# A change to a kernel

A Trainium2 kernel in Tile. Each change is traced through the code before it is run; then its result is given, and at the end why.

## The inputs

From the reference program:

~~~python
D_MODEL = 1024
BATCH = 1
SEQ = 256
DEPTH = 2
GRID_W = 64
CTX_LEN = 256
A_HEADS = 8
A_KV_HEADS = 2
A_HEAD_DIM = 64
A_WINDOW = 128
A_BLOCK = 128
ROPE_BASE = 10000.0
B_HEADS = 4
B_DK = 128
B_DV = 128
C_HEADS = 4
C_DK = 96
C_DV = 192
C_GATE_RANK = 16
C_GATE_TAU = 16.0
D_GROUPS = 4
D_GROUP_DIM = 64
CHUNK = 64
N_EXPERTS = 16
N_GROUPS = 4
E_PER_GROUP = N_EXPERTS // N_GROUPS
TOP_K = 2
D_FF = 512
N_EVEN = (DEPTH + 1) // 2
N_ODD = DEPTH // 2
A_Q = A_HEADS * A_HEAD_DIM
A_KV = A_KV_HEADS * A_HEAD_DIM
B_KW = B_HEADS * B_DK
B_VW = B_HEADS * B_DV
C_KW = C_HEADS * C_DK
C_VW = C_HEADS * C_DV
D_W = D_GROUPS * D_GROUP_DIM
IN_EVEN = A_Q + 2 * A_KV + 3 * B_KW + 2 * B_VW
MIX_EVEN = A_Q + B_VW
IN_ODD = 2 * C_KW + 2 * C_VW + 2 * C_GATE_RANK + D_W
MIX_ODD = C_VW + D_W
DEEPNORM_ALPHA = (2 * DEPTH) ** 0.25
DEEPNORM_BETA = (8 * DEPTH) ** -0.25
LN_EPS = 1e-5
NEG = -1e30
kernel_name = "hybrid_dit_swa_hgrn2_gla_fnet_moe"
_drawn_inputs = setup_inputs
def setup_inputs(seed: int = 0) -> dict:
    key = jax.random.key(seed)
    ks = jax.random.split(key, 24)
    f32 = jnp.float32
    D = D_MODEL
    def nrm(k, shape, scale):
        return jax.random.normal(k, shape, f32) * scale
    return {
        'x': nrm(ks[0], (BATCH, SEQ, D), 1.0),
        'c': nrm(ks[1], (BATCH, D), 1.0),
        'ctx': nrm(ks[2], (BATCH, CTX_LEN, D), 1.0),
        'c_ctx': nrm(ks[3], (D,), 1.0),
        'w_ada': nrm(ks[4], (DEPTH, D, 6 * D), 0.5 * D ** -0.5),
        'b_ada': nrm(ks[5], (DEPTH, 6 * D), 0.02),
        'ln_g': 1.0 + nrm(ks[6], (DEPTH, 2, D), 0.02),
        'ln_b': nrm(ks[7], (DEPTH, 2, D), 0.02),
        'w_in_even': nrm(ks[8], (N_EVEN, D, IN_EVEN), D ** -0.5),
        'attn_sink': nrm(ks[9], (N_EVEN, A_HEADS), 0.5),
        'hgrn_lb_logits': nrm(ks[10], (2, N_EVEN + 1, B_KW), 0.5),
        'hgrn_norm': 1.0 + nrm(ks[11], (N_EVEN, B_VW), 0.02),
        'w_out_even': nrm(ks[12], (N_EVEN, MIX_EVEN, D), DEEPNORM_BETA * MIX_EVEN ** -0.5),
        'w_in_odd': nrm(ks[13], (N_ODD, D, IN_ODD), D ** -0.5),
        'gla_gate_w': nrm(ks[14], (N_ODD, 2, C_GATE_RANK, C_KW), C_GATE_RANK ** -0.5),
        'gla_gate_b': nrm(ks[15], (N_ODD, 2, C_KW), 0.5),
        'gla_norm': 1.0 + nrm(ks[16], (N_ODD, C_VW), 0.02),
        'w_out_odd': nrm(ks[17], (N_ODD, MIX_ODD, D), DEEPNORM_BETA * MIX_ODD ** -0.5),
        'w_router': nrm(ks[18], (D, N_EXPERTS), D ** -0.5),
        'b_router': nrm(ks[19], (N_EXPERTS,), 0.01),
        'w_expert_gate': nrm(ks[20], (DEPTH, N_EXPERTS, D, D_FF), D ** -0.5),
        'w_expert_up': nrm(ks[21], (DEPTH, N_EXPERTS, D, D_FF), D ** -0.5),
        'w_expert_down': nrm(ks[22], (DEPTH, N_EXPERTS, D_FF, D), DEEPNORM_BETA * D_FF ** -0.5),
    }
def setup_inputs(seed=0):
    import zlib
    import numpy as np
    out = dict(_drawn_inputs(seed))
    spreads = {}
    factors = {'ctx': 3.476,
     'c_ctx': 2.684,
     'b_ada': 2.959,
     'attn_sink': 8.0,
     'hgrn_lb_logits': 3.048,
     'hgrn_norm': 33.391,
     'gla_gate_w': 5.016,
     'gla_gate_b': 3.971,
     'gla_norm': 45.571}
    for name, (base, spread) in spreads.items():
        noise = np.random.default_rng([zlib.crc32(name.encode()), seed]).standard_normal(out[name].shape)
        drawn = base * np.exp(spread * noise) if base else spread * noise
        out[name] = __import__('jax').numpy.asarray(drawn.astype(out[name].dtype))
    for name, factor in factors.items():
        out[name] = (out[name] * factor).astype(out[name].dtype)
    return out
~~~

## The kernel

This version passes the check below. Parts that the changes do not touch are left out, as marked.

~~~python
from contextlib import ExitStack
import numpy as np
import concourse.bass as bass
import concourse.tile as tile
from concourse import mybir
from concourse._compat import with_exitstack
FP = mybir.dt.float32
BF = mybir.dt.bfloat16
I32 = mybir.dt.int32
AF = mybir.ActivationFunctionType
OP = mybir.AluOpType
AX = mybir.AxisListType
PSUM = bass.MemoryType.PSUM
DRAM = bass.MemoryType.DRAM
D = 1024
NE = 16
ALPHA = float(4 ** 0.25)
EPS = 1e-5
BIG = 65536.0
NW = 3
NX = 4
def _consts():
    cols = {}
    parts = []
    off = 0
    def add(name, a):
        nonlocal off
        a = np.asarray(a, np.float32)
        b = np.zeros((128, a.shape[1]), np.float32)
        b[: a.shape[0]] = a
        cols[name] = (off, a.shape[1])
        off += a.shape[1]
        parts.append(b)
    p = np.arange(128)
    add("ident", np.eye(128))
# ... lines 36 to 46 left out
    for i in range(128):
        q = i % 32
        perm[i + 16 if q < 16 else i - 16, i] = 1
    add("perm", perm)
    t = np.arange(256)
# ... lines 52 to 54 left out
    for i in range(128):
        d = i % 64
        pos = (t // 64 if d < 32 else t % 64).astype(np.float32)
        ang = (pos * inv[d % 16]).astype(np.float32)
        cos[i] = np.cos(ang.astype(np.float64))
        sin[i] = np.sin(ang.astype(np.float64)) * (-1 if d % 32 < 16 else 1)
    add("cos", cos)
    add("sin", sin)
# ... lines 63 to 65 left out
    same = (a // 64) == (b // 64)
# ... lines 67 to 99 left out
    for g in range(2):
        s = slice(64 * g, 64 * g + 64)
        cd[s, s] = np.cos(ph) / 128
        sd[s, s] = -np.sin(ph) / 128
    base = np.concatenate(parts, 1)
    dftc = np.concatenate([dft, cd, sd], 1).astype(np.float32)
    return base, cols, dftc
_CST, _COL, _DFT = _consts()
@with_exitstack
def hybrid_dit_kernel(ctx: ExitStack, tc: tile.TileContext, *aps, dbg=None, stop=99):
    nc = tc.nc
    (x, c, ctxin, c_ctx, w_ada, b_ada, ln_g, ln_b, w_in_even, attn_sink, lbl, hgrn_norm, w_out_even,
     w_in_odd, gla_gate_w, gla_gate_b, gla_norm, w_out_odd, w_router, b_router,
     w_gate, w_up, w_down, cst_d, dft_d, out) = aps
    dbg = dbg or {}
    def dump(name, ap):
        if name in dbg:
            nc.gpsimd.dma_start(dbg[name], ap)
    cp = ctx.enter_context(tc.tile_pool(name="cp", bufs=1))
    wp = ctx.enter_context(tc.tile_pool(name="wp", bufs=NW))
    mm = ctx.enter_context(tc.tile_pool(name="mm", bufs=4, space=PSUM))
    tr = ctx.enter_context(tc.tile_pool(name="tr", bufs=2, space=PSUM))
    ac = ctx.enter_context(tc.tile_pool(name="ac", bufs=2, space=PSUM))
    dr = ctx.enter_context(tc.tile_pool(name="dr", bufs=1, space=DRAM))
    def mmt():
        return mm.tile([128, 512], FP, name="mm", tag="mm")
    def trt():
        return tr.tile([128, 512], FP, name="tr", tag="tr")
    def act(t_):
        return ac.tile([128, 512], FP, name="ac", tag="ac")
    cst = cp.tile([128, _CST.shape[1]], FP, name="cst")
    nc.scalar.dma_start(cst, cst_d)
    def C(name, rows=128):
        o, n = _COL[name]
        return cst[:rows, o:o + n]
    ident = C("ident")
    u32 = mybir.dt.uint32
    h = cp.tile([128, 4, D], FP, name="h")
    nc.scalar.dma_start(h[:, 2:4, :], x[0].rearrange("(b p) n -> p b n", p=128))
    nc.gpsimd.dma_start(h[:, 0:2, :], ctxin[0].rearrange("(b p) n -> p b n", p=128))
    def load_w(src, k, n, pool=wp):
        w = pool.tile([128, k, n], FP, name="w", tag="w")
        nc.sync.dma_start(w, src.rearrange("(k p) n -> p k n", p=128))
        return w
    small = ctx.enter_context(tc.tile_pool(name="small", bufs=2))
    cc = cp.tile([16, 128], FP, name="cc")
# ... lines 146 to 148 left out
    sT = cp.tile([128, 8, 32], FP, name="sT")
# ... lines 150 to 153 left out
    bada = cp.tile([12, 2, 512], FP, name="bada")
    nc.gpsimd.dma_start(bada, b_ada.rearrange("l (j n) -> j l n", n=512))
    cols = cp.tile([128, 2, 4, 8, 2], FP, name="cols")
    adap = ctx.enter_context(tc.tile_pool(name="adap", bufs=2))
    def ada_part(l, j):
        w = load_w(w_ada[l][:, j * 512:(j + 1) * 512], 8, 512)
        ps = mmt()
        nc.tensor.matmul(ps[0:32, :], C("e12", 12)[:, j * 32:(j + 1) * 32], bada[:, l, :],
                         start=True, stop=False, skip_group_check=True)
        for k in range(8):
            g = k % 4
            nc.tensor.matmul(ps[32 * g:32 * g + 32, :], sT[:, k, :], w[:, k, :],
                             start=(k < 4 and g > 0), stop=k >= 4, skip_group_check=True,
                             tile_position=(0, 32 * g))
        sb = adap.tile([128, 512], FP, name="adas", tag="adas")
        nc.scalar.copy(sb, ps)
        return sb
    def ada_col(l, j, slot, add1):
        sb = ada_part(l, j)
        ps = trt()
        for f in range(4):
            nc.tensor.matmul(ps[:, 2 * f:2 * f + 2], sb[:, f * 128:(f + 1) * 128], C("sel2"), start=True, stop=True,
                             skip_group_check=True)
        o = cols[:, l, slot, (j % 2) * 4:(j % 2) * 4 + 4, :]
        nc.vector.tensor_scalar(o, ps[:, 0:8].rearrange("p (f r) -> p f r", r=2), float(add1), None, op0=OP.add)
    def ada_row(l, j, dsts, add1=0.0):
        sb = ada_part(l, j)
        hh = (j % 2) * 512
        for name, dst in dsts:
            ps = mmt()
            nc.tensor.matmul(ps, C(name), sb, start=True, stop=True)
            if add1:
                nc.vector.tensor_scalar(dst[:, hh:hh + 512], ps, float(add1), None, op0=OP.add)
            else:
                nc.vector.tensor_copy(dst[:, hh:hh + 512], ps)
    def rstd_of(dst, var, n):
        v = small.tile([128, n], FP, name="v", tag="rs_v")
        y = small.tile([128, n], FP, name="y", tag="rs_y")
        t = small.tile([128, n], FP, name="t", tag="rs_t")
        nc.vector.tensor_scalar(v, var, EPS, None, op0=OP.add)
        nc.scalar.activation(y, v, AF.Ln)
        nc.scalar.activation(y, y, AF.Exp, scale=-0.5)
        nc.vector.tensor_tensor(t, y, y, op=OP.mult)
        nc.vector.tensor_tensor(t, t, v, op=OP.mult)
        nc.vector.tensor_scalar(t, t, -0.5, 1.5, op0=OP.mult, op1=OP.add)
        nc.vector.tensor_tensor(dst, y, t, op=OP.mult)
    def ln_stats(blks):
        n = len(blks)
        mv = small.tile([128, n, 2], FP, name="mv", tag="mv")
        rs = small.tile([128, n], FP, name="rs", tag="rs")
        for i, b in enumerate(blks):
            st = small.tile([128, 2, 6], FP, name="st", tag="st")
            nc.vector.bn_stats(st[:, 0, :], h[:, b, 0:512])
            nc.vector.bn_stats(st[:, 1, :], h[:, b, 512:1024])
            nc.vector.bn_aggr(mv[:, i, :], st)
        rstd_of(rs, mv[:, :, 1], n)
        return mv, rs
    tmpp = ctx.enter_context(tc.tile_pool(name="tmpp", bufs=2))
    def transposed_u(l, blks, uT, pool):
        mv, rs = ln_stats(blks)
        n = len(blks)
        xn = pool.tile([128, 4, D], FP, name="xn", tag="mix")
# ... lines 216 to 226 left out
    def row_bcast(dst, src_row):
        nc.gpsimd.dma_start(dst[0:1, :], src_row)
        nc.gpsimd.partition_broadcast(dst, dst[0:1, :])
    def ln_affine(blks, gt, bt):
        mv, rs = ln_stats(blks)
        for i, b in enumerate(blks):
            nc.vector.scalar_tensor_tensor(h[:, b, :], h[:, b, :], mv[:, i, 0:1], gt, op0=OP.subtract, op1=OP.mult)
            nc.vector.scalar_tensor_tensor(h[:, b, :], h[:, b, :], rs[:, i:i + 1], bt, op0=OP.mult, op1=OP.add)
    def out_proj(l, mixT, wos, blks, tokoff, gtiles):
        for b in blks:
            gt = gtiles[0] if b < 2 else gtiles[1]
            for n in range(2):
                ps = mmt()
                for k in range(8):
                    s = b * 128 - tokoff
                    nc.tensor.matmul(ps, mixT[:, k, s:s + 128], wos[n][:, k, :], start=k == 0, stop=k == 7)
                tm = tmpp.tile([128, 512], FP, name="opt", tag="opt")
                nc.vector.tensor_tensor(tm, ps, gt[:, n * 512:(n + 1) * 512], op=OP.mult)
                hs = h[:, b, n * 512:(n + 1) * 512]
                nc.vector.scalar_tensor_tensor(hs, hs, ALPHA, tm, op0=OP.mult, op1=OP.add)
    def chunk_att(at, kt, qq, nb, d):
        ap = mmt()
        av = ap.rearrange("p (b t) -> p b t", b=4)
        msk = C("ub" if d else "uf").bitcast(u32)
        rng = []
        for i in range(4):
            ps, c0 = i * 32, (i // 2) * 64
            if (i % 2 == 0) != (d == 1):
                rng.append((ps, c0, c0 + 64))
            else:
                rng.append((ps, ps, ps + 32))
        for b in range(nb):
            for ps, lo, hi in rng:
                nc.tensor.matmul(av[ps:ps + 32, b, lo:hi], kt[:, b, ps:ps + 32], qq[:, b, 1, lo:hi], start=True,
                                 stop=True, skip_group_check=True, tile_position=(0, ps))
        for ps, lo, hi in rng:
            nc.vector.copy_predicated(at[ps:ps + 32, :, lo:hi],
                                      msk[ps:ps + 32, None, lo:hi].to_broadcast([32, nb, hi - lo]),
                                      av[ps:ps + 32, 0:nb, lo:hi])
    def mixer0():
# ... lines 267 to 270 left out
        with ExitStack() as ms:
            m0 = ms.enter_context(tc.tile_pool(name="m0", bufs=1))
            lb = m0.tile([128, 2, 512], FP, name="lb")
            with tc.tile_pool(name="lbp", bufs=1) as lbp:
                lr = lbp.tile([1, 2, 2, 512], FP, name="lr")
                nc.gpsimd.dma_start(lr, lbl.rearrange("(o d) i n -> o d i n", o=1))
                lm = lbp.tile([1, 2, 512], FP, name="lm")
# ... lines 278 to 286 left out
            m1 = msa.enter_context(tc.tile_pool(name="m1", bufs=1))
            m2 = msa.enter_context(tc.tile_pool(name="m2", bufs=2))
            uT = m1.tile([128, 8, 512], FP, name="uT")
            transposed_u(0, [0, 1, 2, 3], uT, m0)
            dump("uT0", uT)
            if stop < 1:
                return
            win = w_in_even[0]
            def wl(o, n):
                return load_w(win[:, o:o + n], 8, n)
            mixT = m0.tile([128, 8, 512], FP, name="mixT", tag="mix")
            qT = m1.tile([128, 4, 512], FP, name="qT")
            kT = m1.tile([128, 512], FP, name="kT")
            v = m1.tile([128, 4, 128], FP, name="v")
            w = wl(0, 512)
            for g in range(4):
                ps = mmt()
                for k in range(8):
                    for kv in range(2):
                        o = kv * 256 + g * 64
                        nc.tensor.matmul(ps[kv * 64:kv * 64 + 64, :], w[:, k, o:o + 64], uT[:, k, :], start=k == 0,
                                         stop=k == 7, skip_group_check=True, tile_position=(0, kv * 64))
                nc.scalar.mul(qT[:, g, :], ps, 0.125)
            w = wl(512, 256)
# ... lines 311 to 320 left out
            for i in range(5):
                t = kT[:, 256:512] if i == 0 else qT[:, i - 1, 256:512]
                ps = trt()
                nc.tensor.matmul(ps[:, 0:256], C("perm"), t, start=True, stop=True)
                r = m2.tile([128, 256], FP, name="rot", tag="rot")
# ... lines 326 to 330 left out
            sg = m0.tile([128, 2, 4, 512], FP, name="sg")
# ... lines 332 to 338 left out
            hqT = m0.tile([128, 4, 512], FP, name="hqT")
# ... lines 340 to 345 left out
            hi = m0.tile([128, 4, 512], FP, name="hi")
# ... lines 347 to 352 left out
            gate = m0.tile([128, 4, 512], FP, name="gate")
            gnb = m0.tile([128, 512], FP, name="gnb")
# ... lines 355 to 362 left out
            mk = m1.tile([128, 2, 128], BF, name="mk")
            nc.vector.tensor_copy(mk[:, 0, :], C("band0"))
            nc.vector.tensor_copy(mk[:, 1, :], C("band1"))
            idb = m1.tile([128, 128], BF, name="idb")
            nc.vector.tensor_copy(idb, ident)
            snk = m1.tile([128, 8], FP, name="snk")
            row_bcast(snk, attn_sink[0:1, :])
            for b in range(4):
                nk = 2 if b < 2 else 4
                W = nk * 128
                nm = m2.tile([128, 8], FP, name="nm", tag="nm")
                ssum = m2.tile([128, 8], FP, name="ssum", tag="ssum")
                es = m2.tile([128, 8], FP, name="es", tag="es")
                ops = act(0)
                for kv in range(2):
                    pr = slice(kv * 64, kv * 64 + 64)
                    pts = []
                    P = m2.tile([128, 4, 512], FP, name="P", tag="P", bufs=1)
                    for g in range(4):
                        hh = kv * 4 + g
                        sp = mmt()
                        nc.tensor.matmul(sp[:, 0:W], qT[pr, g, b * 128:(b + 1) * 128], kT[pr, 0:W], start=True,
                                         stop=b < 2, skip_group_check=True)
                        if b >= 2:
                            o = 384 if b == 2 else 256
                            nc.tensor.matmul(sp[:, o:o + 128], idb, mk[:, b - 2, :], start=False, stop=True,
                                             skip_group_check=True)
                        nc.vector.tensor_reduce(nm[:, hh:hh + 1], sp[:, 0:W], axis=AX.X, op=OP.max)
                        nc.vector.tensor_scalar(nm[:, hh:hh + 1], nm[:, hh:hh + 1], snk[:, hh:hh + 1], -1.0,
                                                op0=OP.max, op1=OP.mult)
                        nc.scalar.activation(P[:, g, 0:W], sp[:, 0:W], AF.Exp, bias=nm[:, hh:hh + 1],
                                             accum_out=ssum[:, hh:hh + 1])
                    hs = slice(kv * 4, kv * 4 + 4)
                    nc.vector.tensor_tensor(es[:, hs], snk[:, hs], nm[:, hs], op=OP.add)
                    nc.scalar.activation(es[:, hs], es[:, hs], AF.Exp)
                    nc.vector.tensor_tensor(ssum[:, hs], ssum[:, hs], es[:, hs], op=OP.add)
                    nc.vector.reciprocal(ssum[:, hs], ssum[:, hs])
                    dg = m2.tile([128, 4, 128], FP, name="dg", tag="dg")
                    for g in range(4):
                        nc.vector.tensor_scalar(dg[:, g, :], ident, ssum[:, kv * 4 + g:kv * 4 + g + 1], None,
                                                op0=OP.mult)
                    for kb in range(nk):
                        pt = trt()
                        for g in range(4):
                            nc.tensor.matmul(pt[:, g * 128:(g + 1) * 128], P[:, g, kb * 128:(kb + 1) * 128],
                                             dg[:, g, :], start=True, stop=True, skip_group_check=True)
                        pts_ = m2.tile([128, 512], FP, name="pts", tag="pts", bufs=3)
                        if kb % 2:
                            nc.scalar.copy(pts_, pt)
                        else:
                            nc.vector.tensor_copy(pts_, pt)
                        nc.tensor.matmul(ops[pr, :], v[:, kb, pr], pts_, start=kb == 0, stop=kb == nk - 1,
                                         skip_group_check=True, tile_position=(0, kv * 64))
                nc.vector.tensor_copy(mixT[:, 0:4, b * 128:(b + 1) * 128], ops.rearrange("p (g q) -> p g q", g=4))
            dump("attT", mixT[:, 0:4, :])
            if stop < 2:
                return
            msa.close()
            m2 = ms.enter_context(tc.tile_pool(name="m4", bufs=2))
            for hd in range(4):
                hc = slice(hd * 128, hd * 128 + 128)
                ops = act(0)
                qh = []
                ats = []
                Ss = []
                for d in range(2):
                    s_ = sg[:, d, :, hc]
                    f = m2.tile([128, 4, 128], FP, name="f", tag="f")
# ... lines 431 to 433 left out
                    kk = m2.tile([128, 4, 128], FP, name="kk", tag="kk")
                    nc.vector.tensor_scalar(kk, f, -1.0, 1.0, op0=OP.mult, op1=OP.add)
                    nc.scalar.activation(f, f, AF.Ln)
                    gp = mmt()
                    nc.tensor.matmul(gp, C("gb" if d else "gf"), f, start=True, stop=True)
                    kh = m2.tile([128, 4, 128], FP, name="kh", tag="kh")
                    nc.scalar.activation(kh, gp.rearrange("p (b n) -> p b n", b=4), AF.Exp)
                    nc.vector.tensor_tensor(kh, kh, kk, op=OP.mult)
                    qq = m2.tile([128, 4, 2, 128], FP, name="qq", tag="qq")
                    dec = m2.tile([128, 8], FP, name="dec", tag="dec")
                    kt = m2.tile([128, 4, 128], FP, name="kt", tag="kt")
                    uo = _COL["ub" if d else "uf"][0]
                    for hb in range(2):
                        bp = mmt()
# ... lines 448 to 451 left out
                        e1 = m2.tile([128, 2, 2, 128], FP, name="e1", tag="e1")
                        nc.scalar.activation(e1, bv, AF.Exp)
                        e2 = m2.tile([128, 2, 128], FP, name="e2", tag="e2")
# ... lines 455 to 465 left out
                    at = m2.tile([128, 4, 128], FP, name="at", tag="at")
                    nc.gpsimd.memset(at, 0.0)
                    chunk_att(at, kt, qq, 4, d)
                    S = m2.tile([128, 7, 128], FP, name="S", tag="S")
# ... lines 470 to 487 left out
                for b in range(4):
# ... lines 489 to 492 left out
                    for d in range(2):
                        S, order = Ss[d]
                        for hf in range(2):
# ... lines 496 to 498 left out
                            nc.tensor.matmul(ops[hf * 64:hf * 64 + 64, b * 128:(b + 1) * 128],
                                             qh[d][:, b, 0, hf * 64:hf * 64 + 64], S[:, n - 1, :], start=False,
                                             stop=True, skip_group_check=True, tile_position=(0, hf * 64))
                sq = m2.tile([128, 4, 128], FP, name="sq", tag="sq", bufs=1)
                ssq = small.tile([128, 4], FP, name="ssq", tag="ssq")
# ... lines 504 to 507 left out
                rr = small.tile([128, 4], FP, name="rr", tag="rr")
                rstd_of(rr, ssq, 4)
                og = m2.tile([128, 4, 128], FP, name="og", tag="og")
# ... lines 511 to 517 left out
            if stop < 3:
                return
            g1x = m0.tile([128, D], FP, name="g1x", tag="hqT")
            g1c = m0.tile([128, D], FP, name="g1c", tag="hi")
# ... lines 522 to 524 left out
            for n in range(2):
                wt = wp.tile([128, 8, 512], FP, name="w", tag="w")
                src = w_out_even[0][:, n * 512:(n + 1) * 512]
                for kv in range(2):
                    nc.sync.dma_start(wt[kv * 64:kv * 64 + 64, 0:4, :],
                                      src[kv * 256:(kv + 1) * 256, :].rearrange("(g d) n -> d g n", d=64))
                nc.sync.dma_start(wt[:, 4:8, :], src[512:1024, :].rearrange("(k p) n -> p k n", p=128))
                wos.append(wt)
            out_proj(0, mixT, wos, [0, 1, 2, 3], 0, (g1c, g1x))
            dump("h_r1", h)
    def mixer1():
# ... lines 536 to 539 left out
        with ExitStack() as ms:
            m1 = ms.enter_context(tc.tile_pool(name="n1", bufs=1))
            msa = ms.enter_context(ExitStack())
            ma = msa.enter_context(tc.tile_pool(name="na", bufs=1))
            uT = ma.tile([128, 8, 512], FP, name="uT")
            transposed_u(1, [0, 1, 2, 3], uT, ma)
            win = w_in_odd[0]
            def wl(o, n):
                return load_w(win[:, o:o + n], 8, n)
            mixT = m1.tile([128, 8, 256], FP, name="mixT1", tag="mix")
            qT = m1.tile([96, 4, 256], FP, name="qT1")
# ... lines 551 to 557 left out
            kk = m1.tile([128, 4, 384], FP, name="kk1")
# ... lines 559 to 565 left out
            v = m1.tile([128, 4, 768], FP, name="v1")
            rT = m1.tile([33, 512], FP, name="rT")
            nc.vector.memset(rT[32:33, :], 1.0)
            w = wl(768, 384)
            w2 = wl(1152, 416)
            ps = mmt()
            for k in range(8):
                nc.tensor.matmul(ps[0:32, :], w2[:, k, 384:416], uT[:, k, :], start=k == 0, stop=k == 7)
            nc.scalar.copy(rT[0:32, :], ps[0:32, :])
            for i, ww in enumerate((w, w2)):
                for b in range(4):
                    ps = mmt()
# ... lines 578 to 581 left out
            gate = m1.tile([128, 2, 768], FP, name="gate1")
            gnb = m1.tile([128, 768], FP, name="gnb1")
            row_bcast(gnb, gla_norm[0:1, :])
            z = m1.tile([128, 2, 256], FP, name="z1")
            for i in range(2):
                w = wl(1568 + 512 * i, 512)
                for b in range(2):
# ... lines 589 to 592 left out
                    if i == 0:
                        nc.scalar.activation(gate[:, b, 0:512], ps, AF.Silu)
                    else:
                        nc.scalar.activation(gate[:, b, 512:768], ps[:, 0:256], AF.Silu)
                        nc.scalar.copy(z[:, b, :], ps[:, 256:512])
# ... lines 598 to 600 left out
            m2 = ms.enter_context(tc.tile_pool(name="n2", bufs=2))
            gw = m1.tile([33, 2, 384], FP, name="gw")
# ... lines 603 to 606 left out
            lf = m1.tile([128, 2, 4, 384], FP, name="lf")
            for d in range(2):
                for b in range(4):
                    ps = mmt()
                    nc.tensor.matmul(ps[:, 0:384], rT[:, b * 128:(b + 1) * 128], gw[:, d, :], start=True, stop=True)
                    t = m2.tile([128, 384], FP, name="zt", tag="zt")
# ... lines 613 to 617 left out
            IT = 1.0 / 16
            dft = m2.tile([128, _DFT.shape[1]], FP, name="dft", bufs=1)
            nc.gpsimd.dma_start(dft, dft_d)
            for fc in range(2):
# ... lines 622 to 625 left out
                bb = m2.tile([128, 512], FP, name="bb", tag="bb")
# ... lines 627 to 631 left out
            og = m1.tile([128, 2, 768], FP, name="og1")
            for hd in range(4):
                kc = slice(hd * 96, hd * 96 + 96)
                vc = slice(hd * 192, hd * 192 + 192)
                ops = act(0)
                ktp = trt()
# ... lines 638 to 640 left out
                for d in range(2):
                    gp = mmt()
                    nc.tensor.matmul(gp[:, 0:384], C("gb" if d else "gf"), lf[:, d, :, kc], start=True, stop=True)
                    kh = m2.tile([128, 4, 96], FP, name="kh1", tag="kh")
                    nc.scalar.activation(kh, gp[:, 0:384].rearrange("p (b n) -> p b n", b=4), AF.Exp, scale=IT)
                    nc.vector.tensor_tensor(kh, kh, kk[:, :, kc], op=OP.mult)
                    qq = m2.tile([96, 2, 2, 128], FP, name="qq1", tag="qq")
                    dec = m2.tile([96, 8], FP, name="dec1", tag="dec")
                    kt = m2.tile([96, 2, 128], FP, name="kt1", tag="kt")
                    uo = _COL["ub" if d else "uf"][0]
                    bp = mmt()
                    for i in range(2):
                        nc.tensor.matmul(bp[0:96, i * 256:(i + 1) * 256], lf[:, d, 2 + i, kc], cst[:, uo:uo + 256],
                                         start=True, stop=True, skip_group_check=True)
                    dpp = trt()
                    for b in range(4):
                        nc.tensor.matmul(dpp[0:96, 2 * b:2 * b + 2], lf[:, d, b, kc], C("ind"), start=True, stop=True,
                                         skip_group_check=True)
                    nc.scalar.activation(dec, dpp[0:96, 0:8], AF.Exp, scale=IT)
                    bv = bp[0:96, :].rearrange("p (b r t) -> p b r t", b=2, r=2)
                    e1 = m2.tile([96, 2, 2, 128], FP, name="e11", tag="e1")
                    nc.scalar.activation(e1, bv, AF.Exp, scale=IT)
                    e2 = m2.tile([96, 2, 128], FP, name="e21", tag="e2")
# ... lines 664 to 668 left out
                    at = m2.tile([128, 2, 128], FP, name="at1", tag="at")
                    nc.gpsimd.memset(at, 0.0)
                    chunk_att(at, kt, qq, 2, d)
                    S = m2.tile([96, 7, 192], FP, name="S1", tag="S")
                    order = [0, 1, 2, 3, 4, 5, 6, 7] if d == 0 else [3, 2, 1, 0, 7, 6, 5, 4]
                    for n in range(7):
                        ch = order[n]
                        b, hf = ch // 2, ch % 2
                        rs_ = slice(hf * 64, hf * 64 + 64)
                        if n % 2 == 0:
                            dp = mmt()
                        dps = dp[0:96, (n % 2) * 192:(n % 2 + 1) * 192]
                        nc.tensor.matmul(dps, kh[rs_, b, :], v[rs_, b, vc], start=True, stop=True,
                                         skip_group_check=True)
                        if n == 0:
                            nc.vector.tensor_copy(S[:, 0, :], dps)
                        else:
                            nc.vector.scalar_tensor_tensor(S[:, n, :], S[:, n - 1, :], dec[:, ch:ch + 1], dps,
                                                           op0=OP.mult, op1=OP.add)
                    qh.append(qq)
                    ats.append(at)
                    Ss.append((S, order))
                for b in range(2):
                    bs = slice(b * 192, b * 192 + 192)
                    for d in range(2):
                        nc.tensor.matmul(ops[:, bs], ats[d][:, b, :], v[:, 2 + b, vc], start=d == 0, stop=False,
                                         skip_group_check=True)
                    for d in range(2):
                        S, order = Ss[d]
                        for hf in range(2):
                            n = order.index((2 + b) * 2 + hf)
                            nc.tensor.matmul(ops[hf * 64:hf * 64 + 64, bs], qh[d][:, b, 0, hf * 64:hf * 64 + 64],
                                             S[:, n - 1, :], start=False, stop=True, skip_group_check=True,
                                             tile_position=(0, hf * 64))
                sq = m2.tile([128, 2, 192], FP, name="sq1", tag="sq")
                ssq = small.tile([128, 2], FP, name="ssq1", tag="ssq")
# ... lines 705 to 708 left out
                rr = small.tile([128, 2], FP, name="rr1", tag="rr")
# ... lines 710 to 719 left out
            g1x = m1.tile([128, D], FP, name="g1x1", tag="g1x1")
# ... lines 721 to 725 left out
    def moe(l, blks, g2t):
        NB = len(blks)
        NT = NB * 128
        b0 = blks[0]
        with ExitStack() as ms:
            ep = ms.enter_context(tc.tile_pool(name=f"ep{l}", bufs=1))
            er = ms.enter_context(ExitStack())
            e1p = er.enter_context(tc.tile_pool(name=f"e1p{l}", bufs=1))
            e2p = er.enter_context(tc.tile_pool(name=f"e2p{l}", bufs=2))
            wctr = [0]
            def load_x(src, k, n):
                wctr[0] += 1
                return load_w(src, k, n, wp if wctr[0] % 3 == 0 else wx)
            sc = [None, None]
            sh = [None, None]
            need = [1, 0] if l == 0 else [0]
            for r in need:
                sc[r] = e1p.tile([128, D], FP, name=f"sc{r}")
                sh[r] = e1p.tile([128, D], FP, name=f"sh{r}")
# ... lines 745 to 749 left out
            u_d = dr.tile([NT, D], FP, name=f"u_d{l}")
            y_d = dr.tile([2 * NT, D], FP, name=f"y_d{l}")
            uT = e1p.tile([128, 8, 512], FP, name="uTm")
            mv, rs = ln_stats(blks)
            for i, b in enumerate(blks):
                r = 1 if b < 2 else 0
                u = e2p.tile([128, D], FP, name="u", tag="yk")
                nc.vector.scalar_tensor_tensor(u, h[:, b, :], mv[:, i, 0:1], sc[r], op0=OP.subtract, op1=OP.mult)
# ... lines 758 to 766 left out
            wr = e1p.tile([128, 8, 32], FP, name="wr")
            nc.vector.memset(wr, 0.0)
            nc.gpsimd.dma_start(wr[:, :, 0:16], w_router.rearrange("(k p) e -> p k e", p=128))
            brb = e1p.tile([128, 16], FP, name="brb")
            row_bcast(brb, b_router.rearrange("(o e) -> o e", o=1))
            ps = mmt()
            for k in range(8):
                g = k % 4
                nc.tensor.matmul(ps[32 * g:32 * g + 32, 0:NT], wr[:, k, :], uT[:, k, 0:NT], start=k < 4, stop=k >= 4,
                                 skip_group_check=True, tile_position=(0, 32 * g))
            lT = e1p.tile([128, 512], FP, name="lT")
            nc.scalar.copy(lT[:, 0:NT], ps[:, 0:NT])
            ps = trt()
            for i in range(NB):
                nc.tensor.matmul(ps[:, i * 16:(i + 1) * 16], lT[:, i * 128:(i + 1) * 128], C("sel16"), start=True,
                                 stop=True, skip_group_check=True)
            S3 = [128, NB, 16]
            def T3(n, nm_):
                return e1p.tile([128, NB, n], FP, name=nm_)
            def bc(ap, n):
                return ap.to_broadcast([128, NB, n])
            lg = T3(16, "lg")
            mx = T3(1, "mx")
# ... lines 790 to 801 left out
            hi_ = e1p.tile([128, NB * 4, 2], FP, name="hi_")
            lo_ = e1p.tile([128, NB * 4, 2], FP, name="lo_")
# ... lines 804 to 814 left out
            def first_max(val, rev, n, oh):
                nc.vector.tensor_reduce(mx, val, axis=AX.X, op=OP.max)
                nc.vector.tensor_tensor(oh, val, bc(mx, n), op=OP.is_equal)
                nc.vector.tensor_tensor(oh, oh, C(rev)[:, None, :].to_broadcast([128, NB, n]), op=OP.mult)
                nc.vector.tensor_reduce(mx, oh, axis=AX.X, op=OP.max)
                nc.vector.tensor_tensor(oh, oh, bc(mx, n), op=OP.is_equal)
# ... lines 821 to 831 left out
            pw = ep.tile([128, 2, NB], FP, name="pw")
# ... lines 833 to 838 left out
            sw = e1p.tile([128, NB], FP, name="sw")
# ... lines 840 to 843 left out
            A = T3(16, "A")
            nc.vector.tensor_tensor(A, oh[0], oh[1], op=OP.add)
            Ap = e1p.tile([128, NB + 1, 16], FP, name="Ap")
# ... lines 847 to 851 left out
            nc.tensor.matmul(ps[:, 0:NB * 16], C("ones"), Ap[:, 0:NB, :], start=False, stop=True)
            nc.tensor.matmul(ps[:, 128:144], C("ones"), Ap[:, NB, :], start=True, stop=True, skip_group_check=True)
            cnt = e1p.tile([1, 16], FP, name="cnt")
            nc.vector.tensor_copy(cnt, ps[0:1, 128:144])
            cni = ep.tile([1, 2, 16], I32, name="cni")
            nc.vector.tensor_copy(cni[:, 0, :], cnt)
            nb4 = e1p.tile([1, 4, 16], FP, name="nb4")
# ... lines 859 to 864 left out
            R = [T3(128, "R0"), T3(128, "R1")]
            Cm = [e1p.tile([128, NB, 16, 4], FP, name=f"Cm{i}") for i in range(2)]
            rk = e1p.tile([128, 2, NB], FP, name="rk")
            rj = e1p.tile([128, 2, NB], FP, name="rj")
# ... lines 869 to 871 left out
            for i in range(2):
# ... lines 873 to 883 left out
                tk = e1p.tile([128, NB], FP, name=f"tk{i}")
# ... lines 885 to 893 left out
            dsf = e1p.tile([128, 64], FP, name="dsf")
            srf = e1p.tile([128, 64], FP, name="srf")
            idd = ep.tile([128, 64], I32, name="idd")
            ids = ep.tile([128, 64], I32, name="ids")
# ... lines 898 to 901 left out
            nc.vector.tensor_tensor(dsf, dsf, srf, op=OP.add)
            nc.vector.tensor_copy(ids, dsf)
            dump(f"idd{l}", idd)
            er.close()
            e1p = ms.enter_context(tc.tile_pool(name=f"e3p{l}", bufs=1))
            e2p = ms.enter_context(tc.tile_pool(name=f"e4p{l}", bufs=2))
            es = ms.enter_context(ExitStack())
            wx = es.enter_context(tc.tile_pool(name=f"wx{l}", bufs=NX))
            wctr = [0]
            def load_x(src, k, n):
                wctr[0] += 1
                return load_w(src, k, n, wp if wctr[0] % (NW + NX) < NW else wx)
            xg = [e1p.tile([128, D], FP, name=f"xg{i}") for i in range(3)]
            yg = [e1p.tile([128, D], FP, name=f"yg{i}") for i in range(2)]
            for t in xg + yg:
                nc.gpsimd.memset(t, 0.0)
            def gather(t, col):
                nc.gpsimd.indirect_dma_start(out=t, out_offset=None, in_=u_d[:, :],
                                             in_offset=bass.IndirectOffsetOnAxis(ap=col, axis=0),
                                             bounds_check=NT - 1, oob_is_err=False)
            def scatter(ys, dcol):
                nc.gpsimd.indirect_dma_start(out=y_d[:, :],
                                             out_offset=bass.IndirectOffsetOnAxis(ap=dcol, axis=0),
                                             in_=ys, in_offset=None, bounds_check=2 * NT - 1, oob_is_err=False)
            def xpose(xt):
                xT = e2p.tile([128, 8, 128], FP, name="xT", tag="xT")
                for q in range(2):
                    xp = trt()
                    for k in range(4):
                        kk = q * 4 + k
                        nc.tensor.transpose(xp[:, k * 128:(k + 1) * 128], xt[:, kk * 128:(kk + 1) * 128], ident)
                    (nc.vector.tensor_copy if q else nc.scalar.copy)(xT[:, q * 4:q * 4 + 4, :],
                                                                    xp.rearrange("p (k t) -> p k t", k=4))
                return xT
            def block(xT, ws, ys, j):
                w1, w3, w2 = ws
                ts = slice(j * 64, j * 64 + 64)
                hp = mmt()
                for k in range(8):
                    nc.tensor.matmul(hp[0:64, :], xT[:, k, ts], w1[:, k, :], start=k == 0, stop=k == 7,
                                     skip_group_check=True, tile_position=(0, 0))
                    nc.tensor.matmul(hp[64:128, :], xT[:, k, ts], w3[:, k, :], start=k == 0, stop=k == 7,
                                     skip_group_check=True, tile_position=(0, 64))
                hs = e2p.tile([64, 512], FP, name="hs", tag="hs")
                nc.scalar.activation(hs, hp[0:64, :], AF.Silu)
                nc.vector.tensor_tensor(hs, hs, hp[64:128, :], op=OP.mult)
                tp = trt()
                for k in range(4):
                    nc.tensor.transpose(tp[:, k * 64:(k + 1) * 64], hs[:, k * 128:(k + 1) * 128], ident[0:64, 0:64])
                hT = e2p.tile([128, 4, 64], FP, name="hT", tag="hT")
                nc.vector.tensor_copy(hT, tp[:, 0:256].rearrange("p (k t) -> p k t", k=4))
                yp = mmt()
                for k in range(4):
                    for n in range(2):
                        nc.tensor.matmul(yp[n * 64:n * 64 + 64, :], hT[:, k, :], w2[:, k, n * 512:(n + 1) * 512],
                                         start=k == 0, stop=k == 3, skip_group_check=True, tile_position=(0, n * 64))
                nc.scalar.copy(ys[ts, 0:512], yp[0:64, :])
                nc.vector.tensor_copy(ys[ts, 512:1024], yp[64:128, :])
            dcx = e1p.tile([128, 2], I32, name="dcx")
            for e in range(NE):
                ws = (load_x(w_gate[l, e], 8, 512), load_x(w_up[l, e], 8, 512), load_x(w_down[l, e], 4, 1024))
                xt, ys = xg[e % 2], yg[e % 2]
                gather(xt, ids[:, e * 4:e * 4 + 1])
                xT = xpose(xt)
                block(xT, ws, ys, 0)
                cv = nc.values_load(cni[0:1, 0, e:e + 1], min_val=0, max_val=NT)
                with tc.If(cv > 64):
                    block(xT, ws, ys, 1)
                    nb = nc.values_load(cni[0:1, 1, e:e + 1], min_val=0, max_val=4)
                    with tc.For_i(1, nb, 1) as jv:
                        nc.vector.tensor_copy(dcx[:, 0:1], ids[:, bass.ds(jv + e * 4, 1)])
                        nc.vector.tensor_copy(dcx[:, 1:2], idd[:, bass.ds(jv + e * 4, 1)])
                        yx = e2p.tile([128, D], FP, name="yx", tag="yx", bufs=1)
                        gather(xg[2], dcx[:, 0:1])
                        xT2 = xpose(xg[2])
                        block(xT2, ws, yx, 0)
                        block(xT2, ws, yx, 1)
                        scatter(yx, dcx[:, 1:2])
                scatter(ys, idd[:, e * 4:e * 4 + 1])
            es.close()
            e2p = ms.enter_context(tc.tile_pool(name=f"e5p{l}", bufs=2))
            for i, b in enumerate(blks):
                yk = e2p.tile([128, 2, D], FP, name="yk", tag="yk")
                for k in range(2):
                    nc.sync.dma_start(yk[:, k, :], y_d[k * NT + i * 128:k * NT + (i + 1) * 128, :])
                nc.vector.tensor_scalar(yk[:, 0, :], yk[:, 0, :], pw[:, 0, i:i + 1], None, op0=OP.mult)
                nc.vector.scalar_tensor_tensor(yk[:, 0, :], yk[:, 1, :], pw[:, 1, i:i + 1], yk[:, 0, :], op0=OP.mult,
                                               op1=OP.add)
                gt = g2t[0] if b < 2 else g2t[1]
                nc.vector.tensor_tensor(yk[:, 0, :], yk[:, 0, :], gt, op=OP.mult)
                nc.vector.scalar_tensor_tensor(h[:, b, :], h[:, b, :], ALPHA, yk[:, 0, :], op0=OP.mult, op1=OP.add)
        dump(f"h_r2{l}", h)
    def post_ln(l, i, blks):
        with tc.tile_pool(name=f"lnp{l}{i}", bufs=1) as lnp:
            gt = lnp.tile([128, D], FP, name="lng", tag="lng")
            bt = lnp.tile([128, D], FP, name="lnb", tag="lnb")
            row_bcast(gt, ln_g[l, i:i + 1, :])
            row_bcast(bt, ln_b[l, i:i + 1, :])
            ln_affine(blks, gt, bt)
    def finish():
        nc.sync.dma_start(out[0].rearrange("(b p) n -> p b n", p=128), h[:, 2:4, :])
    mixer0()
    if stop < 4:
        return finish()
    post_ln(0, 0, [0, 1, 2, 3])
    dump("h_l0a", h)
    with tc.tile_pool(name="g2p0", bufs=1) as g2p:
        g2x = g2p.tile([128, D], FP, name="g2x")
        g2c = g2p.tile([128, D], FP, name="g2c")
# ... lines 1011 to 1015 left out
    if stop < 5:
        return finish()
    mixer1()
    post_ln(1, 0, [2, 3])
    dump("h_l1a", h)
    with tc.tile_pool(name="g2p1", bufs=1) as g2p:
        g2x = g2p.tile([128, D], FP, name="g2x1")
# ... lines 1023 to 1027 left out
_INS = ['x', 'c', 'ctx', 'c_ctx', 'w_ada', 'b_ada', 'ln_g', 'ln_b', 'w_in_even', 'attn_sink', 'hgrn_lb_logits',
        'hgrn_norm', 'w_out_even', 'w_in_odd', 'gla_gate_w', 'gla_gate_b', 'gla_norm', 'w_out_odd', 'w_router',
        'b_router', 'w_expert_gate', 'w_expert_up', 'w_expert_down']
def kernel(**inputs):
# ... lines 1032 to 1036 left out
    for name, a in feed:
        arrays[f"in_{name}_dram"] = a
        args.append(nc.dram_tensor(f"in_{name}_dram", a.shape, mybir.dt.from_np(a.dtype), kind="ExternalInput").ap())
    args.append(nc.dram_tensor("out_0_dram", (1, 256, 1024), FP, kind="ExternalOutput").ap())
    with tile.TileContext(nc) as tc:
        hybrid_dit_kernel(tc, *args)
    r = _run(nc, [arrays], core_ids=[0])
    return r.results[0]["out_0_dram"]
~~~

## The check

Each version is built for the chip and then run in the instruction-level simulator with its race detector on. The run must end, and the outputs must be finite and agree with the reference within bounds. A version can fail by a data race, a semaphore race, a deadlock, NaN or inf, wrong values, a read of memory that it has not written, or a refusal by the build. The simulator fills memory that was never written with NaN and refuses most reads of bytes that still belong to an earlier tile. Tile gives a tile its slot at its first write; tiles of one tag take their slots in the order in which the code first writes them, while other ready work may be reordered; a deadlock over slots is found when the kernel is built.

## Change 1, to the kernel above

~~~diff
--- before.py
+++ after.py
@@ -18,7 +18,7 @@
 EPS = 1e-5
 BIG = 65536.0
 NW = 3
-NX = 4
+NX = 3
 def _consts():
     cols = {}
     parts = []
@@ -913,7 +913,9 @@
                 return load_w(src, k, n, wp if wctr[0] % (NW + NX) < NW else wx)
             xg = [e1p.tile([128, D], FP, name=f"xg{i}") for i in range(3)]
             yg = [e1p.tile([128, D], FP, name=f"yg{i}") for i in range(2)]
-            for t in xg + yg:
+            xo = e1p.tile([128, D], FP, name="xo")
+            yo = e1p.tile([128, D], FP, name="yo")
+            for t in xg + yg + [xo]:
                 nc.gpsimd.memset(t, 0.0)
             def gather(t, col):
                 nc.gpsimd.indirect_dma_start(out=t, out_offset=None, in_=u_d[:, :],
@@ -923,8 +925,8 @@
                 nc.gpsimd.indirect_dma_start(out=y_d[:, :],
                                              out_offset=bass.IndirectOffsetOnAxis(ap=dcol, axis=0),
                                              in_=ys, in_offset=None, bounds_check=2 * NT - 1, oob_is_err=False)
-            def xpose(xt):
-                xT = e2p.tile([128, 8, 128], FP, name="xT", tag="xT")
+            def xpose(xt, tag="xT"):
+                xT = e2p.tile([128, 8, 128], FP, name="xT", tag=tag, bufs=2 if tag == "xT" else 1)
                 for q in range(2):
                     xp = trt()
                     for k in range(4):
@@ -933,18 +935,21 @@
                     (nc.vector.tensor_copy if q else nc.scalar.copy)(xT[:, q * 4:q * 4 + 4, :],
                                                                     xp.rearrange("p (k t) -> p k t", k=4))
                 return xT
-            def block(xT, ws, ys, j):
-                w1, w3, w2 = ws
+            def up(xT, ws, j):
                 ts = slice(j * 64, j * 64 + 64)
                 hp = mmt()
                 for k in range(8):
-                    nc.tensor.matmul(hp[0:64, :], xT[:, k, ts], w1[:, k, :], start=k == 0, stop=k == 7,
-                                     skip_group_check=True, tile_position=(0, 0))
-                    nc.tensor.matmul(hp[64:128, :], xT[:, k, ts], w3[:, k, :], start=k == 0, stop=k == 7,
-                                     skip_group_check=True, tile_position=(0, 64))
+                    for i in range(2):
+                        nc.tensor.matmul(hp[i * 64:i * 64 + 64, :], xT[:, k, ts], ws[i][:, k, :], start=k == 0,
+                                         stop=k == 7, skip_group_check=True, tile_position=(0, i * 64))
+                return hp
+            def mid(hp):
                 hs = e2p.tile([64, 512], FP, name="hs", tag="hs")
                 nc.scalar.activation(hs, hp[0:64, :], AF.Silu)
                 nc.vector.tensor_tensor(hs, hs, hp[64:128, :], op=OP.mult)
+                return hs
+            def down(hs, ws, ys, j):
+                ts = slice(j * 64, j * 64 + 64)
                 tp = trt()
                 for k in range(4):
                     nc.tensor.transpose(tp[:, k * 64:(k + 1) * 64], hs[:, k * 128:(k + 1) * 128], ident[0:64, 0:64])
@@ -953,31 +958,48 @@
                 yp = mmt()
                 for k in range(4):
                     for n in range(2):
-                        nc.tensor.matmul(yp[n * 64:n * 64 + 64, :], hT[:, k, :], w2[:, k, n * 512:(n + 1) * 512],
+                        nc.tensor.matmul(yp[n * 64:n * 64 + 64, :], hT[:, k, :], ws[2][:, k, n * 512:(n + 1) * 512],
                                          start=k == 0, stop=k == 3, skip_group_check=True, tile_position=(0, n * 64))
                 nc.scalar.copy(ys[ts, 0:512], yp[0:64, :])
                 nc.vector.tensor_copy(ys[ts, 512:1024], yp[64:128, :])
             dcx = e1p.tile([128, 2], I32, name="dcx")
+            W = {}
+            todo = [(e, i) for e in range(NE) for i in range(3)]
+            def load_more(n):
+                for e, i in todo[:n]:
+                    src = (w_gate, w_up, w_down)[i][l, e]
+                    W.setdefault(e, []).append(load_x(src, 8, 512) if i < 2 else load_x(src, 4, 1024))
+                del todo[:n]
+            load_more(NW + NX)
+            for e in range(2):
+                gather(xg[e], ids[:, e * 4:e * 4 + 1])
+            xT = xpose(xg[0])
             for e in range(NE):
-                ws = (load_x(w_gate[l, e], 8, 512), load_x(w_up[l, e], 8, 512), load_x(w_down[l, e], 4, 1024))
-                xt, ys = xg[e % 2], yg[e % 2]
-                gather(xt, ids[:, e * 4:e * 4 + 1])
-                xT = xpose(xt)
-                block(xT, ws, ys, 0)
+                if e + 2 < NE:
+                    gather(xg[(e + 2) % 3], ids[:, (e + 2) * 4:(e + 2) * 4 + 1])
+                ys = yg[e % 2]
+                ws = W.pop(e)
+                hp = up(xT, ws, 0)
+                hs = mid(hp)
+                if e + 1 < NE:
+                    xTn = xpose(xg[(e + 1) % 3])
+                down(hs, ws, ys, 0)
                 cv = nc.values_load(cni[0:1, 0, e:e + 1], min_val=0, max_val=NT)
                 with tc.If(cv > 64):
-                    block(xT, ws, ys, 1)
+                    down(mid(up(xT, ws, 1)), ws, ys, 1)
                     nb = nc.values_load(cni[0:1, 1, e:e + 1], min_val=0, max_val=4)
                     with tc.For_i(1, nb, 1) as jv:
                         nc.vector.tensor_copy(dcx[:, 0:1], ids[:, bass.ds(jv + e * 4, 1)])
                         nc.vector.tensor_copy(dcx[:, 1:2], idd[:, bass.ds(jv + e * 4, 1)])
-                        yx = e2p.tile([128, D], FP, name="yx", tag="yx", bufs=1)
-                        gather(xg[2], dcx[:, 0:1])
-                        xT2 = xpose(xg[2])
-                        block(xT2, ws, yx, 0)
-                        block(xT2, ws, yx, 1)
-                        scatter(yx, dcx[:, 1:2])
+                        gather(xo, dcx[:, 0:1])
+                        xT2 = xpose(xo, "xT2")
+                        for j in range(2):
+                            down(mid(up(xT2, ws, j)), ws, yo, j)
+                        scatter(yo, dcx[:, 1:2])
                 scatter(ys, idd[:, e * 4:e * 4 + 1])
+                load_more(3)
+                if e + 1 < NE:
+                    xT = xTn
             es.close()
             e2p = ms.enter_context(tc.tile_pool(name=f"e5p{l}", bufs=2))
             for i, b in enumerate(blks):
~~~

### Trace

1. Hunks in order.
- `NX` 4 to 3: pool `wx` has 3 slots; the `load_x` modulus becomes 6.
- New tiles `xo`, `yo` [128,1024] fp32 in `e1p`; `xo` joins the memset list, `yo` does not.
- `xpose` takes a tag: "xT" keeps 2 slots, "xT2" gets 1.
- `block` splits into `up` (PSUM "mm"), `mid` ("hs"), `down` ("tr", "hT", "mm").
- `w2` becomes `ws[2]`.
- The expert loop: weights come through `load_more`, gathers run two experts ahead over `xg[0..2]`, the next `xT` is transposed before `down`, the overflow loop uses `xo`, `yo`, "xT2"; tile `yx` goes.

2. Weight slots. `wctr` is incremented, then `wp if wctr[0] % 6 < 3 else wx`. Counts 1,2 go to wp, 3,4,5 to wx, 6 to wp, 7,8 to wp, 9,10,11 to wx, 12 to wp.
- Expert 0: gate wp, up wp, down wx. Expert 1: gate wx, up wx, down wp.
- `load_more(6)` thus takes 3 wp and 3 wx slots, exactly the capacity. Earlier wp tiles (`ada_row` loads) have their readers earlier in the code.
- End of e=0: `load_more(3)` brings expert 2 (7,8,9: wp, wp, wx). Expert 0 held wp, wp, wx, and its last readers, in the `If`, precede this call. Live set: wp {6,7,8}, wx {4,5,9}.
- End of e=1: expert 3 (10,11,12: wx, wx, wp) replaces expert 1's wx, wx, wp.
- The pattern has period 2, so e=7 loads expert 9 into the shape expert 7 frees.
Can a load wait on a slot whose release needs something later? Each new load needs only the release of expert e's tiles, all read before it in code order. No cycle forms. Both shapes are 16384 bytes a partition, so the tag size is unchanged.

3. `todo` and `W`. There are 48 entries; 6 go first, then 3 per trip, so 6+3·14=48 empties it after e=13. `todo[:3]` is empty at e=14, 15. Expert e+2 is loaded at the end of trip e, so `W.pop(e)` always finds gate, up, down in the order i=0,1,2. `(w_gate, w_up, w_down)[i][l, e]` matches the old sources. The `e` in `load_more` is local to it, and the outer `e` is unaffected.

4. Gathers. The prologue fills xg[0] from column 0 and xg[1] from column 4, then `xpose(xg[0])`.
- e=0: gather xg[2] (column 8), `xpose(xg[1])`.
- e=1: gather xg[0] (column 12, expert 3); its last reader was the prologue transpose. `xpose(xg[2])` gives expert 2.
- e=7: gather xg[0] for expert 9; `xpose(xg[2])` gives expert 8, gathered at e=6 into (6+2)%3=2.
- e=13: gather xg[0], column 60, below 64. e=14: `xpose(xg[0])`, expert 15. e=15: neither.
Is a buffer overwritten before its transpose? xg[(e+2)%3] last held expert e−1, transposed on trip e−2, and it differs from xg[(e+1)%3]. These are fixed tiles, so Tile draws the write-after-read edge from the transposes to the gather. Rows skipped by `bounds_check` keep zeros from the memset or finite rows of an earlier expert.

5. Tag "xT", 2 slots. On trip e, `xT` (expert e) and `xTn` (expert e+1) are both live across the `If`. `xTn` takes the slot of expert e−1's tile, whose last reader is `up(xT, ws, 1)` inside the `If` of trip e−1, earlier in code. Had the overflow loop still used "xT", a third live tile would have deadlocked; `xpose(xo, "xT2")` moves it to its own slot. That slot is written and fully read by the two `up` calls within one loop trip, so one buffer suffices. Inside the `If`, `xT` still names expert e, because `xT = xTn` comes after the scatter.

6. PSUM. "mm" has 4 slots: `hp` is released after `mid`, `yp` after the two copies. "tr" has 2: the order on a trip is xp(q=0), xp(q=1), then `tp`, which takes a slot once the first xp is copied out by `nc.scalar.copy`. That copy depends on its four transposes and on the "xT" slot that its tile takes. No PSUM tile is live across the `If`.
In `up`, the matmul order is k outer, i inner, with `hp[0:64]` at column 0 and `hp[64:128]` at column 64. The Trainium skill, page "PSUM — Partial Sum Buffer", states that a first matmul clears the written-bits only on the quadrants it writes. The i=1 start at k=0 touches quadrants 2 and 3 and leaves the gate sum in quadrants 0 and 1 accumulating. `ws[0]` is gate and goes through Silu, `ws[1]` is up, as required.

7. Tag "hs", 2 slots. `hs` now lives across `xpose`, which allocates no "hs". Its reader is the four transposes in `down`. Inside the loop each `mid` result is consumed by the `down` wrapped round it.

8. `yo`, never memset. Who writes it before `scatter(yo, dcx[:, 1:2])`? For j=0, `nc.scalar.copy(ys[ts, 0:512], ...)` and `nc.vector.tensor_copy(ys[ts, 512:1024], ...)` write rows 0:64, all 1024 columns; j=1 writes rows 64:128. All 128×1024 elements are written under the name `yo` on the same trip before the scatter reads them. On the next trip the copies follow the scatter by the default back edge of `tc.For_i`, a full barrier, and no other reader of `yo` exists. When the loop runs zero trips, `yo` is neither written nor read.

9. `xo`. `nc.gpsimd.memset(t, 0.0)` covers it before the first gather, so skipped rows are zero or finite rows of an earlier gather when `xpose` reads all 128. Moving the overflow gather off xg[2] is what keeps the prefetched rows of that buffer intact.

10. `yg`. `ys = yg[e % 2]`: rows 0:64 written every trip, rows 64:128 hold memset zeros or earlier values when `cv <= 64`. The scatter indexes by `idd[:, e*4]`, the same column as that expert's gather in `ids`. The lines building `ids` and `idd` are partly left out, and untouched.

11. GpSimd queue. The order on trip e is gather(e+2), then scatter(e). The gather reads `u_d`, the scatter writes `y_d`; they share no bytes, and the gather's wait is on TensorE work two trips old.

12. SBUF per partition. Removed: one wx slot 16384, `yx` 4096 (tag bufs=1). Added: `xo` 4096, `yo` 4096, "xT2" 4096. Net −8192 bytes, so the space shrinks.

13. Weighing. No slot cycle, wrong index or unwritten read appears in the printed lines. Slot use is exact in wp, wx and "xT", which leaves no margin, but every release precedes the matching first write in code order. Tiles that share a tag's slots (`xTn`, the prefetched weights) written ahead of an `If` and read after it are the new structure; how the builder treats them is not shown, and the printed dependences are acyclic. The riskiest new access is the scatter from the un-zeroed `yo`, closed by `for j in range(2): down(mid(up(xT2, ws, j)), ws, yo, j)`. The version should pass.

Verdict before the run: it passes the check (chance of passing: 80 in 100).

### Result

The version passed the check.

## Why change 1 passed

A near version deadlocked:

~~~text
DeadlockException: Deadlock detected!
Tile w_2658 (needed by I-2659, InstDMACopy from kernel.py::142) is waiting for a slot of tag 'w' (without tag= or offset=, a tile's tag is its name) of pool 'wp' (bufs=3); all of that tag's slots are held by w_2625, w_2627, w_2656.
Tile xT_2800 (needed by I-2730, BassTileConditionalBlock from kernel.py::984) is waiting for a slot of tag 'xT' (without tag= or offset=, a tile's tag is its name) of pool 'e4p0' (bufs=2); all of that tag's slots are held by xT_2643, xT_2685.
[cut]
~~~

From that version to this one:

~~~diff
--- before.py
+++ after.py
@@ -19,5 +19,5 @@
 BIG = 65536.0
 NW = 3
-NX = 4
+NX = 3
 def _consts():
     cols = {}
@@ -926,6 +926,6 @@
                                              out_offset=bass.IndirectOffsetOnAxis(ap=dcol, axis=0),
                                              in_=ys, in_offset=None, bounds_check=2 * NT - 1, oob_is_err=False)
-            def xpose(xt):
-                xT = e2p.tile([128, 8, 128], FP, name="xT", tag="xT")
+            def xpose(xt, tag="xT"):
+                xT = e2p.tile([128, 8, 128], FP, name="xT", tag=tag, bufs=2 if tag == "xT" else 1)
                 for q in range(2):
                     xp = trt()
@@ -964,7 +964,12 @@
                 nc.vector.tensor_copy(ys[ts, 512:1024], yp[64:128, :])
             dcx = e1p.tile([128, 2], I32, name="dcx")
-            def load_e(e):
-                return (load_x(w_gate[l, e], 8, 512), load_x(w_up[l, e], 8, 512), load_x(w_down[l, e], 4, 1024))
-            W = {0: load_e(0), 1: load_e(1)}
+            W = {}
+            todo = [(e, i) for e in range(NE) for i in range(3)]
+            def load_more(n):
+                for e, i in todo[:n]:
+                    src = (w_gate, w_up, w_down)[i][l, e]
+                    W.setdefault(e, []).append(load_x(src, 8, 512) if i < 2 else load_x(src, 4, 1024))
+                del todo[:n]
+            load_more(NW + NX)
             for e in range(2):
                 gather(xg[e], ids[:, e * 4:e * 4 + 1])
@@ -972,5 +977,4 @@
             for e in range(NE):
                 if e + 2 < NE:
-                    W[e + 2] = load_e(e + 2)
                     gather(xg[(e + 2) % 3], ids[:, (e + 2) * 4:(e + 2) * 4 + 1])
                 ys = yg[e % 2]
@@ -989,9 +993,10 @@
                         nc.vector.tensor_copy(dcx[:, 1:2], idd[:, bass.ds(jv + e * 4, 1)])
                         gather(xo, dcx[:, 0:1])
-                        xT2 = xpose(xo)
+                        xT2 = xpose(xo, "xT2")
                         for j in range(2):
                             down(mid(up(xT2, ws, j)), ws, yo, j)
                         scatter(yo, dcx[:, 1:2])
                 scatter(ys, idd[:, e * 4:e * 4 + 1])
+                load_more(3)
                 if e + 1 < NE:
                     xT = xTn
~~~

The place most open to breakage was tag "xT" with its 2 slots. `xTn = xpose(xg[(e + 1) % 3])` is written before the `If`. It cannot be released until the next trip's `up` calls, and `xT` is still read inside the `If`. Both slots are therefore held across the block.

In the near version, `xT2 = xpose(xo)` asked for a third "xT" tile inside the block. The message shows this: `xT_2800`, needed by the conditional block I-2730, waits while `xT_2643` and `xT_2685` (`xT` and `xTn`, the only two "xT" tiles written before the first `If`) hold both slots. The code and the message give the rule: when the tiles of one tag live across the `If` hold all of its `bufs` slots, no further tile of that tag can be written inside it. `xpose(xo, "xT2")` keeps this version right. The original kernel had no `xTn`, so a slot stayed free. Tile found the deadlock while building, so no program existed.

The wait of `w_2658` comes from `W[e + 2] = load_e(e + 2)` at the top of the trip. With modulus 7, counts 1, 2, 7 and 8 go to wp, so a fourth wp tile is requested while expert 0's two are unread. Whether that wait alone deadlocks is not run. Here `load_more(NW + NX)` fills exactly 3+3 slots, and `load_more(3)` follows the `If`. The pass settles nothing about the chip.

The trace in hindsight. The forecast was right. Step 5 decided it: it named the third live "xT" tile and the line `xpose(xo, "xT2")` that removes it. Step 2 matched each weight load to the slots freed before it.

Step 12 is true: "Net −8192 bytes". `e2p` has `bufs=2` and "xT" keeps 2 slots, so the listed terms recount as −16384 − 4096 + 3·4096 = −8192 and stand. 

Step 2's remark on earlier `ada_row` loads and step 10's pairing of `ids` with `idd` rested on left-out lines. The pass settles step 13's doubt about tiles written ahead of an `If` and read after it, for the builder and simulator.

To carry over. When a change prefetches the next trip's tile ahead of a `tc.If`, check at the least, for each tag with a tile first written inside the block, that the tiles live across it do not hold all of its `bufs` slots. Also check, for each prefetch load placed before the last reader of the slot it needs, that no cycle forms: that reader must not wait on the load.
